# A change to a kernel

A Trainium2 kernel in Tile for eight cores. Each change is traced through the code before it is run; then its result is given, and at the end why.

## The inputs

From the reference program:

~~~python
D_MODEL = 1024
BATCH = 1
SEQ = 1024
DEPTH = 2
GRID_W = 64
CTX_LEN = 256
HEAD_DIM = 64
ROPE_THETA = 10000.0
EPS = 1e-6
ATTN_SCALE = HEAD_DIM ** -0.5
Q_BLOCK = 128
ATT_WIDTH = D_MODEL // 2
ATT_HEADS = ATT_WIDTH // HEAD_DIM
ATT_KV_HEADS = ATT_HEADS // 4
ATT_GROUP = ATT_HEADS // ATT_KV_HEADS
ATT_KV_WIDTH = ATT_KV_HEADS * HEAD_DIM
POOL_WINDOWS = (2, 4, 8, 16)
POOL_WIDTH = D_MODEL // 4
POOL_GROUP_DIM = POOL_WIDTH // len(POOL_WINDOWS)
NA_WIDTH = D_MODEL // 4
NA_HEADS = NA_WIDTH // HEAD_DIM
NA_KH_MAX = 8
NA_KW = 16
MIX_WIDTH = ATT_WIDTH + POOL_WIDTH + NA_WIDTH
IN_SPLITS = (ATT_WIDTH, ATT_KV_WIDTH, ATT_KV_WIDTH, ATT_WIDTH,
             POOL_WIDTH, POOL_WIDTH,
             NA_WIDTH, NA_WIDTH, NA_WIDTH, NA_WIDTH)
IN_OFFSETS = tuple(int(o) for o in np.cumsum((0,) + IN_SPLITS))
IN_WIDTH = IN_OFFSETS[-1]
SPLIT_POINTS = IN_OFFSETS[1:-1]
kernel_name = "hybrid_parallel_heads_diffusion_block"
_drawn_inputs = setup_float32
def setup_float32(seed: int = 0) -> dict:
    key = jax.random.key(0)
    ks = jax.random.split(key, 16)
    f32 = jnp.float32
    n = lambda k, shape: jax.random.normal(k, shape, f32)
    return {
        "x": n(ks[0], (BATCH, SEQ, D_MODEL)),
        "c": n(ks[1], (BATCH, D_MODEL)),
        "ctx": n(ks[2], (BATCH, CTX_LEN, D_MODEL)),
        "c_ctx": n(ks[3], (D_MODEL,)),
        "norm_gain": 1.0 + 0.02 * n(ks[4], (DEPTH, D_MODEL)),
        "w_mod": 0.5 * D_MODEL ** -0.5 * n(ks[5], (DEPTH, D_MODEL, 3 * D_MODEL)),
        "b_mod": 0.02 * n(ks[6], (DEPTH, 3 * D_MODEL)),
        "w_in": D_MODEL ** -0.5 * n(ks[7], (DEPTH, D_MODEL, IN_WIDTH)),
        "att_q_gain": 1.0 + 0.02 * n(ks[8], (DEPTH, HEAD_DIM)),
        "att_k_gain": 1.0 + 0.02 * n(ks[9], (DEPTH, HEAD_DIM)),
        "pool_w": POOL_GROUP_DIM ** -0.5 * n(ks[10], (DEPTH, len(POOL_WINDOWS), POOL_GROUP_DIM, POOL_GROUP_DIM)),
        "pool_scale": 1.0 + 0.02 * n(ks[11], (DEPTH, POOL_WIDTH)),
        "na_q_gain": 1.0 + 0.02 * n(ks[12], (DEPTH, HEAD_DIM)),
        "na_k_gain": 1.0 + 0.02 * n(ks[13], (DEPTH, HEAD_DIM)),
        "na_rpb": 0.1 * n(ks[14], (DEPTH, NA_HEADS, 2 * NA_KH_MAX - 1, 2 * NA_KW - 1)),
        "w_out": MIX_WIDTH ** -0.5 * n(ks[15], (DEPTH, MIX_WIDTH, D_MODEL)),
    }
def setup_float32(seed=0):
    import zlib
    import numpy as np
    out = dict(_drawn_inputs(seed))
    spreads = {}
    factors = {'ctx': 5.203,
     'norm_gain': 8.0,
     'b_mod': 4.77,
     'att_q_gain': 8.0,
     'att_k_gain': 8.0,
     'pool_scale': 8.0,
     'na_q_gain': 8.0,
     'na_k_gain': 8.0,
     'na_rpb': 28.187}
    for name, (base, spread) in spreads.items():
        noise = np.random.default_rng([zlib.crc32(name.encode()), seed]).standard_normal(out[name].shape)
        drawn = base * np.exp(spread * noise) if base else spread * noise
        out[name] = __import__('jax').numpy.asarray(drawn.astype(out[name].dtype))
    for name, factor in factors.items():
        out[name] = (out[name] * factor).astype(out[name].dtype)
    return out
def setup_inputs():
    return {k: jnp.asarray(v).astype(jnp.bfloat16) for k, v in setup_float32(0).items()}
~~~

## The kernel

This version passes the check below.

~~~python
from contextlib import ExitStack
import numpy as np
import concourse.bass as bass
import concourse.tile as tile
from concourse import mybir
F32 = mybir.dt.float32
F16 = mybir.dt.float16
BF = mybir.dt.bfloat16
ACT = mybir.ActivationFunctionType
ALU = mybir.AluOpType
AX = mybir.AxisListType
GROUPS = [list(range(8))]
EPS = 1e-6
NEG = -30000.0
MARGIN = 512
SHIFT = 434
RAWN = SHIFT + 186 + 3 * 465 + 9 * 31 + 64
RPB = 4 * 15 * 31
def input_shard_spec():
    c = ("core_a", "core_b", "hbm")
    return {
        "x": (None, c, None),
        "ctx": (None, c, None),
        "w_mod": (None, None, c),
        "b_mod": (None, c),
    }
def const_table():
    t = np.zeros((128, 512), np.float16)
    t[:, 0:128] = np.eye(128)
    for b in range(2):
        t[64 * b:64 * b + 64, 128 + 64 * b:192 + 64 * b] = 1.0
    for m in range(128):
        if m % 32 < 16:
            t[m + 16, 256 + m] = -1.0
        else:
            t[m - 16, 256 + m] = 1.0
    t[:, 384:512] = np.eye(128)[::-1]
    return t
def core_table():
    t = np.zeros((8, 128, 1280), np.float32)
    d = np.arange(128)
    inv = 10000.0 ** (-((d % 16).astype(np.float64)) / 16.0)
    for c in range(8):
        tok = 128 * c + np.arange(128)
        row, col = tok // 64, tok % 64
        pos = np.where(((d % 64) < 32)[:, None], row[None, :], col[None, :])
        ang = pos * inv[:, None]
        t[c, :, 0:128] = np.cos(ang)
        t[c, :, 128:160] = 1.0
        t[c, :, 160:288] = np.sin(ang)
        for j in range(2):
            for half in range(2):
                w = (2, 4, 8, 16)[2 * j + half]
                ps = slice(64 * half, 64 * half + 64)
                for n, base, seq, off in ((128, 128 * c, 1024, 0), (32, 32 * c, 256, 128)):
                    g = base + np.arange(n)
                    lo = np.maximum(g - w // 2, 0)
                    hi = np.minimum(g + w // 2 - 1, seq - 1)
                    t[c, ps, 320 + 160 * j + off:320 + 160 * j + off + n] = 1.0 / (hi - lo + 1)
        s = min(max(c - 2, 0), 3)
        r = 2 * c + np.arange(128) // 64
        qc = np.arange(128) % 64
        r0 = np.clip(r - 4, 0, 8)
        c0 = np.clip(qc - 8, 0, 48)
        kr = 2 * s + np.arange(640) // 64
        kc = np.arange(640) % 64
        ok = ((kr[None, :] >= r0[:, None]) & (kr[None, :] < r0[:, None] + 8)
              & (kc[None, :] >= c0[:, None]) & (kc[None, :] < c0[:, None] + 16))
        t[c, :, 640:1280] = np.where(ok, 0.0, NEG)[::-1]
    return t.astype(np.float16)
def kernel(tc, ins, outs):
    nc = tc.nc
    with ExitStack() as es:
        Kernel(tc, nc, ins, outs, es).run()
def weave(*lists):
    n = max(len(x) for x in lists)
    done = [0] * len(lists)
    for i in range(n):
        for k, x in enumerate(lists):
            to = (i + 1) * len(x) // n
            for f in x[done[k]:to]:
                f()
            done[k] = to
class Kernel:
    def __init__(self, tc, nc, ins, outs, es):
        self.tc, self.nc, self.ins, self.outs = tc, nc, ins, outs
        self.p = es.enter_context(tc.sbuf_pool(name="per", bufs=1))
        self.w = es.enter_context(tc.sbuf_pool(name="wts", bufs=1))
        self.t = es.enter_context(tc.sbuf_pool(name="tmp", bufs=2))
        self.ps = es.enter_context(tc.psum_pool(name="ps", bufs=1))
    def sm(self, shape, dt=F32):
        return self.ps.tile(shape, dt, name="sm", tag="sm", bufs=3)
    def st(self, shape=(128, 512), dt=F32):
        return self.ps.tile(list(shape), dt, name="st", tag="st", bufs=4)
    def ot(self, shape):
        return self.ps.tile(shape, F32, name="ot", tag="ot", bufs=1)
    def mm(self, out, l, r, start=True, stop=True, skip=False):
        return self.nc.tensor.matmul(out, lhsT=l, rhs=r, start=start, stop=stop, skip_group_check=skip)
    def after(self, inst, dep, sync=True):
        cls = mybir.DependencyClass.Sync if sync else mybir.DependencyClass.NoSync
        self.tc.add_manual_dep(inst.ins, dep.ins.name, mybir.DependencyInfo(cls, mybir.DependencyReason.DATA), reason="order of loads")
    def load_w(self, W, l, names, dep=None):
        nc, w = self.nc, self.w
        wi = self.ins["w_in"][l].rearrange("(j p) n -> p j n", p=128)
        wo = self.ins["w_out"][l]
        span = {"kva": (512, 768), "nk": (2048, 2304), "nv": (2304, 2560), "nq": (1792, 2048), "zb": (1280, 1792), "aq": (0, 512), "ag": (768, 1280), "ng": (2560, 2816)}
        for name in names:
            if name == "o":
                o = w.tile([128, 8, 1024], BF, name="wo", tag="wo")
                ds = [nc.sync.dma_start(out=o[0:64, 0:4, :], in_=wo[0:256, :].rearrange("(i p) n -> p i n", p=64)),
                      nc.sync.dma_start(out=o[64:128, 0:4, :], in_=wo[256:512, :].rearrange("(i p) n -> p i n", p=64)),
                      nc.sync.dma_start(out=o[:, 4:8, :], in_=wo[512:1024, :].rearrange("(j p) n -> p j n", p=128))]
            else:
                a, b = span[name]
                o = w.tile([128, 8, b - a], BF, name=name, tag=name)
                ds = [nc.sync.dma_start(out=o[:], in_=wi[:, :, a:b])]
            W[name] = o
            if dep is not None:
                for d in ds:
                    self.after(d, dep)
    def run(self):
        eng = mybir.EngineType
        with self.tc.manual_schedule(engines={eng.PE, eng.DVE, eng.Activation, eng.Pool}):
            self.body()
    def body(self):
        nc, tc, ins, p = self.nc, self.tc, self.ins, self.p
        nc.scalar.preload_act_table_set("natural_log_exp_and_others")
        CC = p.tile([128, 2, 8], BF, name="CC")
        XN = p.tile([128, 1024], BF, name="XN", tag="XN")
        CN = p.tile([32, 1024], BF, name="CN", tag="CN")
        SRa = p.tile([22, 128], BF, name="SRa")
        SRb = p.tile([12, 128], BF, name="SRb")
        IB = p.tile([128, 128], BF, name="IB")
        self.IB = IB
        CT = p.tile([128, 512], F16, name="CT")
        nc.sync.dma_start(out=IB[:], in_=nc.inline_tensor(np.eye(128).astype(mybir.dt.np(BF)), name="identb")[:, :])
        nc.scalar.dma_start(out=CN[:], in_=ins["ctx"][0])
        nc.gpsimd.dma_start(out=CC[:, 1, :], in_=ins["c_ctx"].rearrange("(p j) -> p j", j=8))
        nc.sync.dma_start(out=XN[:], in_=ins["x"][0])
        nc.scalar.dma_start(out=CC[:, 0, :], in_=ins["c"][0].rearrange("(p j) -> p j", j=8))
        WM = []
        wm = p.tile([128, 8, 512], BF, name="wm0", tag="wm0")
        nc.sync.dma_start(out=wm[:, :, 0:384], in_=ins["w_mod"][0].rearrange("(p j) n -> p j n", j=8))
        WM.append(wm)
        nc.scalar.dma_start(out=SRa[16:22, :], in_=ins["b_mod"].rearrange("l (j p) -> (l j) p", p=128))
        nc.scalar.dma_start(out=CT[:], in_=nc.inline_tensor(const_table(), name="constt")[:, :])
        nc.gpsimd.dma_start(out=SRa[0:16, :], in_=ins["norm_gain"].rearrange("l (j p) -> (l j) p", p=128))
        nc.gpsimd.dma_start(out=SRb[0:4, :], in_=ins["pool_scale"].rearrange("l (j p) -> (l j) p", p=128))
        for i, n in enumerate(("att_q_gain", "att_k_gain", "na_q_gain", "na_k_gain")):
            nc.gpsimd.dma_start(out=SRb[4 + 2 * i:6 + 2 * i, :].rearrange("l (t d) -> l t d", t=2),
                                in_=ins[n][:, :].unsqueeze(1).to_broadcast([2, 2, 64]))
        self.I16, self.BO, self.ROT = CT[:, 0:128], CT[:, 128:256], CT[:, 256:384]
        self.ONE = p.tile([128, 128], BF, name="ONE")
        nc.vector.memset(self.ONE[:], 1.0)
        self.J16 = CT[:, 384:512]
        pid = nc.partition_id()
        self.pid = pid
        self.s = (pid >= 3) + (pid >= 4) + (pid >= 5)
        ctab = nc.inline_tensor(core_table(), name="coret")
        TB = p.tile([128, 1280], F16, name="TB")
        self.COS, self.SIN, self.INV, self.MASK = TB[:, 0:160], TB[:, 160:320], TB[:, 320:640], TB[:, 640:1280]
        W = {}
        self.load_w(W, 0, ["kva"])
        self.epsb = p.tile([128, 1], F32, name="epsb")
        nc.vector.memset(self.epsb[:], EPS)
        self.forty = p.tile([128, 1], F32, name="forty")
        nc.vector.memset(self.forty[:], 40.0)
        self.setup_bufs()
        SC0 = p.tile([128, 2, 8], F32, name="SC0")
        SC = p.tile([128, 8, 2], F16, name="SC")
        nc.scalar.activation(SC0[:], CC[:], ACT.Exp, scale=-1.0)
        nc.vector.tensor_scalar_add(SC0[:], SC0[:], 1.0)
        nc.vector.reciprocal(SC0[:], SC0[:])
        nc.vector.tensor_mul(SC[:].rearrange("p j v -> p v j"), CC[:], SC0[:])
        XT = p.tile([128, 8, 160], F32, name="XT")
        self.XT = XT
        sqs = []
        for g in range(2):
            q = self.st([128, 4, 256], BF)
            for jj in range(4):
                j = 4 * g + jj
                nc.tensor.transpose(q[:, jj, 0:128], XN[:, 128 * j:128 * j + 128], IB[:])
                nc.tensor.transpose(q[:, jj, 128:160], CN[:, 128 * j:128 * j + 128], IB[0:32, 0:32])
            nc.vector.tensor_copy(XT[:, 4 * g:4 * g + 4, :], q[:, :, 0:160])
            sq = self.t.tile([128, 4, 160], BF, name="sqs", bufs=2)
            nc.scalar.activation(sq[:], q[:, :, 0:160], ACT.Square)
            sqs.append(sq)
        SM = p.tile([128, 34], F32, name="SM")
        pt = self.sm([128, 22], BF)
        nc.tensor.transpose(pt[:], SRa[:], IB[0:22, 0:22])
        nc.vector.tensor_copy(SM[:, 0:22], pt[:])
        self.SM = SM
        MG = [self.mod(0, WM[0], SC)]
        self.after(nc.sync.dma_start(out=TB[:], in_=ctab[bass.ds(pid, 1)].rearrange("o p f -> (o p) f")), self.mp)
        self.load_w(W, 0, ["nk", "aq", "nq", "nv", "zb"], self.mp)
        self.SSQ = self.ot([128, 160])
        for j in range(8):
            self.mm(self.SSQ[:], self.ONE[:], sqs[j // 4][:, j % 4, :], j == 0, j == 7)
        pt = self.sm([128, 12], BF)
        nc.tensor.transpose(pt[:], SRb[:], IB[0:12, 0:12])
        nc.vector.tensor_copy(SM[:, 22:34], pt[:])
        nc.vector.tensor_scalar_mul(SM[:, 26:28], SM[:, 26:28], 0.125)
        nc.vector.tensor_scalar_mul(SM[:, 30:32], SM[:, 30:32], 0.125)
        MG.append(None)
        self.W1 = {}
        for l in range(2):
            self.layer(l, W if l == 0 else self.W1, MG, WM, SC)
        self.final()
    def mod(self, l, wm, SC):
        nc, tc, p = self.nc, self.tc, self.p
        q = self.sm([128, 3, 2])
        for cc in range(3):
            for j in range(8):
                self.mm(q[:, cc, :], wm[:, j, cc * 128:cc * 128 + 128], SC[:, j, :], j == 0, j == 7)
        MP = p.tile([128, 6], F32, name=f"MP{l}")
        self.mp = nc.vector.tensor_add(MP[:].rearrange("p (c v) -> p c v", v=2), q[:],
                             self.SM[:, 16 + 3 * l:19 + 3 * l].unsqueeze(2).to_broadcast([128, 3, 2]))
        MG = p.tile([128, 8, 6], F32, name=f"MG{l}")
        with tc.collective(replica_groups=GROUPS, shared_outs=[MG[:]], sems=1, stream=f"m{l}") as cc:
            inc = cc.remote_dma_broadcast_einops(MG[:], MP[:], remote_sem=cc.sems[0], repeat="R p f -> S p R f")
            cc.wait_inc(cc.sems[0], inc, acquire=[MG[:]])
        return MG
    def rstd(self, out, q, n, shape):
        nc = self.nc
        ln = self.t.tile(shape, F32, name="ln" + str(shape[1]))
        nc.scalar.activation(ln[:], q, ACT.Ln, scale=1.0 / n, bias=self.epsb[:, 0:1])
        nc.scalar.activation(out, ln[:], ACT.Exp, scale=-0.5)
    def setup_bufs(self):
        nc, p = self.nc, self.p
        self.KA = [p.tile([128, 8, 160], F16, name=f"KA{i}") for i in range(2)]
        self.QA = [p.tile([128, 4, 128], F16, name=f"QA{i}") for i in range(2)]
        self.QC = [p.tile([128, 4, 32], F16, name=f"QC{i}") for i in range(2)]
        self.KC = [p.tile([128, 256], F16, name=f"KC{i}") for i in range(2)]
        self.KN = [p.tile([128, 2, 896], F16, name=f"KN{i}") for i in range(2)]
        self.QZ = [p.tile([128, 2, 160], F16, name=f"QZ{i}") for i in range(2)]
        self.QM = [p.tile([128, 2, 160], F16, name=f"QM{i}") for i in range(2)]
        for k in range(2):
            o = slice(64, 128) if k == 0 else slice(0, 64)
            for T in (self.KA, self.KC):
                nc.gpsimd.memset(T[k][o], 1.0)
            for T in (self.QA, self.QC, self.QZ, self.QM):
                nc.vector.memset(T[k][o], 0.0)
        self.KP = p.tile([128, 3, 160], F16, name="KP")
        self.VP = p.tile([128, 6, 65], F16, name="VP")
        self.VPc = p.tile([32, 6, 65], F16, name="VPc")
        nc.vector.memset(self.VP[:, :, 64:65], 1.0)
        nc.vector.memset(self.VPc[:, :, 64:65], 1.0)
        self.KG = p.tile([128, 8, 2, 160], F16, name="KG")
        self.VG = p.tile([128, 8, 6, 65], F16, name="VG")
        self.VN = p.tile([128, 5, 4, 65], F16, name="VN")
        self.VC = p.tile([128, 2, 6, 65], F16, name="VC")
        self.Z = p.tile([128, 2, 192], F32, name="Z")
        self.ZE = p.tile([128, 2, 32], F16, name="ZE")
        self.ZG = p.tile([128, 10, 64], F16, name="ZG")
        nc.vector.memset(self.ZG[:, 0, :], 0.0)
        nc.vector.memset(self.ZG[:, 9, :], 0.0)
        self.Vd = [nc.dram_tensor(f"vctx{l}", [256, 390], F16) for l in range(2)]
        PW = p.tile([128, 2, 2, 128], BF, name="PW")
        nc.vector.memset(PW[:], 0.0)
        self.PW = PW
        z = p.tile([1, MARGIN], BF, name="zrow")
        nc.vector.memset(z[:], 0.0)
        self.zrow = z
    def load_small(self):
        nc = self.nc
        for k in range(2):
            nc.gpsimd.memset(self.KN[k][slice(64, 128) if k == 0 else slice(0, 64)], 1.0)
        PW, z = self.PW, self.zrow
        pw = self.ins["pool_w"].rearrange("l (j t) i o -> t i (l j) o", t=2)
        for h in range(2):
            nc.gpsimd.dma_start(out=PW[64 * h:64 * h + 64, :, :, 64 * h:64 * h + 64].rearrange("p l j o -> p (l j) o"), in_=pw[h])
        wd = 2 * MARGIN + 2 * RPB
        self.scr = nc.dram_tensor("rpbs", [1, wd], BF)
        nc.gpsimd.dma_start(out=self.scr[:, 0:MARGIN], in_=z[:])
        nc.gpsimd.dma_start(out=self.scr[:, MARGIN + 2 * RPB:wd], in_=z[:])
        nc.gpsimd.dma_start(out=self.scr[:, MARGIN:MARGIN + 2 * RPB],
                            in_=self.ins["na_rpb"].rearrange("l h a b -> (l h a b)").unsqueeze(0))
    def load_bias(self, dep):
        nc, p = self.nc, self.p
        self.RAW = []
        for l in range(2):
            raw = p.tile([128, RAWN], BF, name=f"braw{l}")
            src = bass.AP(tensor=self.scr, offset=MARGIN + l * RPB + 6 * 31 - 48 - SHIFT, ap=[[31, 2], [1, 64], [1, RAWN]])
            self.after(nc.sync.dma_start(out=raw[:], in_=src), dep)
            self.RAW.append(raw)
    def bias(self, l):
        nc = self.nc
        B = self.p.tile([128, 4, 640], F16, name=f"BIAS{l}")
        e = (self.s - self.pid) * 62 + SHIFT
        r = self.RAW[l]
        for h in range(4):
            win = r[:, bass.ds(e + h * 465, 9 * 31 + 64)]
            src = bass.AP(tensor=win.tensor, offset=win.offset, ap=[win.ap[0], [31, 10], [1, 64]])
            nc.gpsimd.tensor_add(B[:, h, :].rearrange("p (a b) -> p a b", b=64), src, self.MASK.rearrange("p (a b) -> p a b", b=64))
        return B
    def layer(self, l, W, MG, WM, SC):
        nc, tc, p, t = self.nc, self.tc, self.p, self.t
        SM, XT = self.SM, self.XT
        ctxq = l == 0
        TW = 160 if ctxq else 128
        mg = MG[l][:].rearrange("p r (c v) -> p (r c) v", v=2)
        rs = t.tile([128, 160], F32, name="rsx", bufs=1)
        self.rstd(rs[:], self.SSQ[:], 1024, [128, 160])
        Aa = t.tile([128, 8, 2], F32, name="Aa", bufs=1)
        nc.vector.scalar_tensor_tensor(Aa[:], mg[:, 8:16, :], 1.0, SM[:, 8 * l:8 * l + 8].unsqueeze(2).to_broadcast([128, 8, 2]),
                                       op0=ALU.add, op1=ALU.mult)
        H = p.tile([128, 8, 160], F16, name="H")
        if l == 1:
            nc.gpsimd.memset(self.QA[0][64:65], 0.0)
            nc.gpsimd.memset(self.QA[1][0:1], 0.0)
        hn = t.tile([128, 8, 160], F32, name="G", tag="G", bufs=1)
        hc = t.tile([128, 8, 32], F32, name="hc", bufs=1)
        bc = lambda a: a.unsqueeze(2).to_broadcast([128, 4, 32])
        for g in range(2):
            js = slice(4 * g, 4 * g + 4)
            nc.gpsimd.tensor_mul(hc[:, js, :], XT[:, js, 128:160], bc(Aa[:, js, 1]))
        for g in range(4):
            js = slice(2 * g, 2 * g + 2)
            nc.vector.tensor_mul(hn[:, js, 0:128], XT[:, js, 0:128], rs[:, 0:128].unsqueeze(1).to_broadcast([128, 2, 128]))
        rsb = rs[:, 128:160].unsqueeze(1).to_broadcast([128, 4, 32])
        for g in range(2):
            js = slice(4 * g, 4 * g + 4)
            nc.gpsimd.tensor_mul(hc[:, js, :], hc[:, js, :], rsb)
            nc.gpsimd.tensor_add(H[:, js, 128:160], hc[:, js, :], bc(mg[:, js, 1]))
        for j in range(8):
            if j % 2:
                nc.scalar.activation(H[:, j, 0:128], hn[:, j, 0:128], ACT.Identity, scale=Aa[:, j, 0:1], bias=mg[:, j, 0:1])
            else:
                nc.vector.tensor_scalar(H[:, j, 0:128], hn[:, j, 0:128], Aa[:, j, 0:1], mg[:, j, 0:1], op0=ALU.mult, op1=ALU.add)
        def proj(out, wt, tw):
            for j in range(8):
                self.mm(out, wt(j), H[:, j, 0:tw], j == 0, j == 7)
        def proj2(out, w, i, tw):
            for j in range(8):
                for k in range(2):
                    c0 = 64 * i + 256 * k
                    self.mm(out[64 * k:64 * k + 64], w[:, j, c0:c0 + 64], H[:, j, 0:tw], j == 0, j == 7)
        def qknorm(raw, q, tag, sh):
            sq = t.tile([128] + sh, BF, name="sq" + tag, bufs=1)
            nc.scalar.activation(sq[:], raw, ACT.Square)
            f = sq[:].rearrange("p b c f -> p (b c) f") if len(sh) == 3 else sq[:]
            qf = [q[:, b, c, :] for b in range(sh[0]) for c in range(sh[1])] if len(sh) == 3 else [q[:, c, :] for c in range(sh[0])]
            for c, o in enumerate(qf):
                self.mm(o, self.BO, f[:, c, :])
            r = t.tile([128] + sh, F32, name="rs" + tag, bufs=1)
            nc.scalar.activation(r[:], q, ACT.Ln, scale=1.0 / 64, bias=self.epsb[:, 0:1])
            nc.scalar.activation(r[:], r[:], ACT.Exp, scale=-0.5)
            return r
        gcol = {n: SM[:, 26 + 2 * i + l:27 + 2 * i + l] for i, n in enumerate(("aq", "ak", "nq", "nk"))}
        lo, hi, full = slice(0, 64), slice(64, 128), slice(0, 128)
        KA, QA, KN, QZ, QM, QC, KC = self.KA, self.QA, self.KN, self.QZ, self.QM, self.QC, self.KC
        souts = [KA[0][lo], KA[1][hi], self.KG[:], self.VG[:], self.ZG[:, 1:9, :]]
        with tc.collective(replica_groups=GROUPS, shared_outs=souts + [self.Vd[l][:, :]], sems=6, stream=f"l{l}") as cc:
            sem = cc.sems
            qn = t.tile([128, 2, 2, TW], F16, name="qn", bufs=1)
            t1 = t.tile([128, 2, 2, TW], F16, name="rt1", bufs=1)
            t2 = t.tile([128, 2, 2, TW], F16, name="rt2", bufs=1)
            cb = self.COS.unsqueeze(1).to_broadcast([128, 2, 160])[:, :, 0:TW]
            sb = self.SIN.unsqueeze(1).to_broadcast([128, 2, 160])[:, :, 0:TW]
            qq = [self.st([128, 3, 160]) for b in range(2)]
            qs = [self.st([128, 3, 160]) for b in range(2)]
            gate_loads = []
            def q_chunk(b, c):
                if c < 2:
                    proj2(qq[b][:, c, 0:TW], W["aq"], 2 * b + c, TW)
                else:
                    proj(qq[b][:, 2, 0:TW], lambda j: W["nq"][:, j, 128 * b:128 * b + 128], TW)
            def q_norm(b):
                r = qknorm(qq[b][:, :, 0:TW], qs[b][:, :, 0:TW], "q%d" % b, [3, TW])
                gate_loads.append(nc.vector.scalar_tensor_tensor(qn[:, b], qq[b][:, 0:2, 0:TW], gcol["aq"], r[:, 0:2], op0=ALU.mult, op1=ALU.mult))
                nc.vector.tensor_mul(t1[:, b], qn[:, b], cb)
                for k, rows in ((0, lo), (1, hi)):
                    nc.vector.scalar_tensor_tensor(QZ[k][rows, b, 0:TW], qq[b][rows, 2, 0:TW], gcol["nq"][rows], r[rows, 2],
                                                   op0=ALU.mult, op1=ALU.mult)
            def q_rope(b):
                q = self.sm([128, 2, 160])
                for c in range(2):
                    self.mm(q[:, c, 0:TW], self.ROT, qn[:, b, c])
                nc.vector.tensor_mul(t2[:, b], q[:, :, 0:TW], sb)
                for k, rows in ((0, lo), (1, hi)):
                    nc.vector.tensor_add(QA[k][rows, 2 * b:2 * b + 2, :], t1[rows, b, :, 0:128], t2[rows, b, :, 0:128])
            kq = self.sm([128, 1, 160])
            proj(kq[:, 0, :], lambda j: W["kva"][:, j, 0:128], 160)
            kq2 = self.ot([128, 2, 160])
            proj(kq2[:, 0, :], lambda j: W["nk"][:, j, 0:128], 160)
            ks = self.sm([128, 1, 160])
            r = qknorm(kq[:], ks[:], "k", [1, 160])
            proj(kq2[:, 1, :], lambda j: W["nk"][:, j, 128:256], 160)
            q_chunk(0, 0)
            kn = t.tile([128, 160], F16, name="kn", bufs=1)
            nc.vector.scalar_tensor_tensor(kn[:], kq[:, 0, :], gcol["ak"], r[:, 0, :], op0=ALU.mult, op1=ALU.mult)
            kr = self.sm([128, 160])
            self.mm(kr[:], self.ROT, kn[:])
            k1 = t.tile([128, 160], F16, name="kt1", bufs=1)
            k2 = t.tile([128, 160], F16, name="kt2", bufs=1)
            nc.vector.tensor_mul(k1[:], kn[:], self.COS)
            nc.vector.tensor_mul(k2[:], kr[:], self.SIN)
            kadd = nc.vector.tensor_add(self.KP[:, 0, :], k1[:], k2[:])
            i0 = cc.remote_dma_broadcast_einops(KA[0][lo], self.KP[lo, 0, :], remote_sem=sem[0], repeat="R p f -> S p R f")
            i1 = cc.remote_dma_broadcast_einops(KA[1][hi], self.KP[hi, 0, :], remote_sem=sem[1], repeat="R p f -> S p R f")
            q_chunk(0, 1)
            ks = self.sm([128, 2, 160])
            r = qknorm(kq2[:], ks[:], "n", [2, 160])
            nc.vector.scalar_tensor_tensor(self.KP[:, 1:3, :], kq2[:], gcol["nk"], r[:], op0=ALU.mult, op1=ALU.mult)
            i2 = cc.remote_dma_broadcast_einops(self.KG[:], self.KP[:, 1:3, :], remote_sem=sem[2], repeat="R p c f -> S p R c f")
            q_chunk(0, 2)
            q_chunk(1, 0)
            q_norm(0)
            if l == 0:
                self.load_w(W, 0, ["ag", "ng"], gate_loads[0])
            q_chunk(1, 1)
            q_chunk(1, 2)
            vx = self.ot([128, 384])
            for j in range(8):
                self.mm(vx[:, 0:128], H[:, j, 0:128], W["kva"][:, j, 128:256], j == 0, j == 7)
            q_norm(1)
            for j in range(8):
                self.mm(vx[:, 128:384], H[:, j, 0:128], W["nv"][:, j, :], j == 0, j == 7)
            q_rope(0)
            vadd = nc.vector.tensor_copy(self.VP[:, :, 0:64], vx[:].rearrange("p (h d) -> p h d", d=64))
            i3 = cc.remote_dma_broadcast_einops(self.VG[:].rearrange("p r h d -> p r (h d)"), self.VP[:].rearrange("p h d -> p (h d)"),
                                                remote_sem=sem[3], repeat="R p f -> S p R f")
            if l == 0:
                self.load_small()
                self.load_bias(vadd)
            vc = self.sm([32, 384])
            for j in range(8):
                self.mm(vc[:, 0:128], H[:, j, 128:160], W["kva"][:, j, 128:256], j == 0, j == 7)
            q_rope(1)
            for j in range(8):
                self.mm(vc[:, 128:384], H[:, j, 128:160], W["nv"][:, j, :], j == 0, j == 7)
            nc.scalar.copy(self.VPc[:, :, 0:64], vc[:].rearrange("p (h d) -> p h d", d=64))
            i4 = cc.remote_dma_broadcast_einops(self.Vd[l][:, :], self.VPc[:].rearrange("p h d -> p (h d)"),
                                                remote_sem=sem[4], repeat="R p f -> S (R p) f")
            zq = self.ot([128, 2, 160])
            for c in range(2):
                proj(zq[:, c, 0:TW], lambda j: W["zb"][:, j, 128 * c:128 * c + 128], TW)
            Z = self.Z
            zo = self.ZE[:].rearrange("p c (a b) -> p c a b", b=8)
            nc.vector.tensor_copy(zo[:, :, 0:2, :], zq[:, :, 0:128].rearrange("p c (a b) -> p c a b", b=8)[:, :, 0:16:15, :])
            if ctxq:
                nc.vector.tensor_copy(zo[:, :, 2:4, :], zq[:, :, 128:160].rearrange("p c (a b) -> p c a b", b=8)[:, :, 0:4:3, :])
            nc.scalar.copy(Z[:, :, 8:136], zq[:, :, 0:128])
            if ctxq:
                nc.scalar.copy(Z[:, :, 152:184], zq[:, :, 128:160])
            i5 = cc.remote_dma_broadcast_einops(self.ZG[:, 1:9, :], self.ZE[:].rearrange("p c f -> p (c f)"), remote_sem=sem[5],
                                                repeat="R p f -> S p R f")
            cc.wait_inc(sem[0], i0, acquire=[KA[0][lo]])
            cc.wait_inc(sem[1], i1, acquire=[KA[1][hi]])
            cc.wait_inc(sem[2], i2, acquire=[self.KG[:]])
            cc.wait_inc(sem[3], i3, acquire=[self.VG[:]])
            cc.wait_inc(sem[4], i4, acquire=[self.Vd[l][:, :]])
            cc.wait_inc(sem[5], i5, acquire=[self.ZG[:, 1:9, :]])
        s = self.s
        for k, rows in ((0, lo), (1, hi)):
            kcc = nc.gpsimd.tensor_copy(KC[k][rows, :].rearrange("p (r f) -> p r f", r=8), KA[k][rows, :, 128:160])
        for k, rows in ((0, lo), (1, hi)):
            nc.gpsimd.tensor_copy(KN[k][rows, :, 0:640].rearrange("p c (r f) -> p r c f", r=5),
                                  self.KG[rows, bass.ds(s, 5), :, 0:128])
            nc.gpsimd.tensor_copy(KN[k][rows, :, 640:896].rearrange("p c (r f) -> p r c f", r=8),
                                  self.KG[rows, :, :, 128:160])
        vcd = nc.sync.dma_start(out=self.VC[:].rearrange("p c h d -> p c (h d)"), in_=self.Vd[l][:, :].rearrange("(c p) f -> p c f", p=128))
        if l == 0:
            self.load_w(W, 0, ["o"], vcd)
            wm = p.tile([128, 8, 384], BF, name="wm1")
            self.after(nc.sync.dma_start(out=wm[:], in_=self.ins["w_mod"][1].rearrange("(p j) n -> p j n", j=8)), vcd)
            WM.append(wm)
            self.load_w(self.W1, 1, ["kva", "nk", "aq", "nq", "nv", "zb", "ag", "ng"], vcd)
        G = t.tile([128, 8, 160], F32, name="G", tag="G", bufs=1)
        GE = t.tile([128, 8, 160], F32, name="GE", bufs=1)
        SG = t.tile([128, 8, 160], BF, name="SG", bufs=1)
        gq = {}
        def gate(c):
            if c % 3 == 0:
                gq[c // 3] = self.st([128, 3, 160])
            o = gq[c // 3][:, c % 3, 0:TW]
            if c < 4:
                proj2(o, W["ag"], c, TW)
            elif c < 6:
                proj(o, lambda j: W["zb"][:, j, 256 + 128 * (c - 4):384 + 128 * (c - 4)], TW)
            else:
                proj(o, lambda j: W["ng"][:, j, 128 * (c - 6):128 * (c - 6) + 128], TW)
        def gate_evac(b):
            n = 3 if b < 2 else 2
            nc.scalar.activation(GE[:, 3 * b:3 * b + n, 0:TW], gq[b][:, 0:n, 0:TW], ACT.Relu, bias=self.forty[:, 0:1])
            nc.scalar.copy(G[:, 3 * b:3 * b + n, 0:TW], gq[b][:, 0:n, 0:TW])
        def silu():
            g, e = G[:, :, 0:TW], GE[:, :, 0:TW]
            return [lambda: nc.scalar.activation(e, e, ACT.Exp, scale=-1.0, bias=self.forty[:, 0:1]),
                    lambda: nc.scalar.activation(e, e, ACT.Ln, bias=1.0),
                    lambda: nc.scalar.activation(e, e, ACT.Exp, scale=-1.0),
                    lambda: nc.gpsimd.tensor_mul(SG[:, :, 0:TW], g, e)]
        if ctxq:
            for b in range(2):
                for k, rows in ((0, lo), (1, hi)):
                    nc.gpsimd.tensor_add(QC[k][rows, 2 * b:2 * b + 2, :], t1[rows, b, :, 128:160], t2[rows, b, :, 128:160])
        for k, rows in ((0, lo), (1, hi)):
            nc.gpsimd.tensor_copy(QM[k][rows, :, 0:TW], QZ[k][rows, :, 0:TW])
        nc.gpsimd.tensor_copy(self.VN[:], self.VG[:, bass.ds(s, 5), 2:6, :])
        if l == 0:
            self.BIAS = [self.bias(0)]
        self.B = self.BIAS[l]
        MIX = t.tile([128, 8, 160], BF, name="MIX", bufs=1)
        self.SG, self.MIX = SG, MIX
        self.ON = t.tile([128, 4, 2, 64], F16, name="ON", bufs=1)
        m0, aug0 = self.att_max(0)
        m1, aug1 = self.att_max(1)
        mn, augn = self.na_max()
        A = self.att_pv(0)
        S = silu()
        weave(m0, [lambda c=c: gate(c) for c in range(6)])
        gate_evac(0)
        weave(m1[:2])
        aug0()
        gate_evac(1)
        gate(6)
        gate(7)
        gate_evac(2)
        pool_out = self.pool_branch(l, Z, SG, MIX, ctxq)
        if l == 0:
            self.BIAS.append(self.bias(1))
        weave(m1[2:], A[:3] + S[:1] + A[3:5] + S[1:2] + A[5:7])
        aug1()
        weave(mn[:3], A[7:] + S[2:])
        A = self.att_pv(1)
        C = self.ctx_attention(SG, MIX) if ctxq else []
        weave(mn[3:], A[:7], C[:3])
        augn()
        weave(A[7:], C[3:])
        pool_out()
        if l == 0:
            MG[1] = self.mod(1, WM[1], SC)
        q = self.sm([128, 4, 128], F16)
        for i in range(4):
            nc.tensor.transpose(q[:, i, :], self.ON[:, i].rearrange("p k d -> p (k d)"), self.I16)
        nc.vector.tensor_mul(MIX[:, 0:4, 0:128], q[:], SG[:, 0:4, 0:128])
        y = []
        def out_mm(n, order, first, last):
            if n % 3 == 0 and first:
                y.append(self.sm([128, 3, 160]))
            for a, j in enumerate(order):
                self.mm(y[n // 3][:, n % 3, 0:TW], W["o"][:, j, 128 * n:128 * n + 128], MIX[:, j, 0:TW],
                        first and n % 3 == 0 and a == 0, last and a == len(order) - 1, skip=True)
        self.na_attention(SG, MIX, [lambda n=n: out_mm(n, (4, 5, 0, 1, 2, 3), True, False) for n in range(6)])
        if l == 0:
            self.SSQ = self.ot([128, 160])
            yc = t.tile([128, 8, 32], F32, name="yc", bufs=1)
        else:
            self.XO = p.tile([128, 8, 128], BF, name="XO", tag="XN")
        for n in range(6):
            out_mm(n, (6, 7), False, True)
        for n in range(6, 8):
            out_mm(n, (4, 5, 0, 1, 2, 3, 6, 7), True, True)
        for n0 in (0, 3, 6):
            m = min(3, 8 - n0)
            yb = y[n0 // 3]
            if l == 0:
                nc.scalar.copy(yc[:, n0:n0 + m, :], yb[:, 0:m, 128:160])
                nc.gpsimd.tensor_mul(yc[:, n0:n0 + m, :], yc[:, n0:n0 + m, :], mg[:, 16 + n0:16 + n0 + m, 1].unsqueeze(2).to_broadcast([128, m, 32]))
                nc.gpsimd.tensor_add(XT[:, n0:n0 + m, 128:160], XT[:, n0:n0 + m, 128:160], yc[:, n0:n0 + m, :])
            for i in range(m):
                n = n0 + i
                dst = self.XO[:, n, :] if l == 1 else XT[:, n, 0:128]
                nc.vector.scalar_tensor_tensor(dst, yb[:, i, 0:128], mg[:, 16 + n, 0:1], XT[:, n, 0:128], op0=ALU.mult, op1=ALU.add)
        if l == 0:
            for n0 in (0, 3, 6):
                m = min(3, 8 - n0)
                sq = t.tile([128, 3, 160], BF, name="sqx", bufs=2)
                nc.scalar.activation(sq[:, 0:m, :], XT[:, n0:n0 + m, :], ACT.Square)
                for i in range(m):
                    self.mm(self.SSQ[:], self.ONE[:], sq[:, i, :], n0 + i == 0, n0 + i == 7)
        if l == 0:
            self.load_w(self.W1, 1, ["o"])
    def att_max(self, k):
        nc, t = self.nc, self.t
        mrow = (slice(64, 65), slice(0, 1))[k]
        QA, KA = self.QA[k], self.KA[k]
        MX = t.tile([128, 4, 3], F32, name="MX", bufs=2)
        NM = t.tile([128, 4], F16, name="NM", bufs=2)
        def half(i, h):
            q = self.sm([128, 512])
            self.mm(q[:], QA[:, i, :], KA[:, 4 * h:4 * h + 4, 0:128])
            nc.vector.tensor_reduce(MX[:, i, h:h + 1], q[:], axis=AX.X, op=ALU.max)
        def ctx(ip):
            q = self.sm([128, 2, 256])
            for ii in range(2):
                self.mm(q[:, ii, :].rearrange("p (r f) -> p r f", f=32), QA[:, 2 * ip + ii, :], KA[:, :, 128:160])
            nc.vector.tensor_reduce(MX[:, 2 * ip:2 * ip + 2, 2:3], q[:], axis=AX.X, op=ALU.max)
        def negmax():
            nc.vector.tensor_reduce(NM[:], MX[:], axis=AX.X, op=ALU.max, negate=True)
        def aug():
            q = self.sm([128, 4, 128])
            for i in range(4):
                self.mm(q[mrow, i, :], NM[:, i:i + 1], self.I16)
            nc.scalar.copy(QA[mrow], q[mrow])
        u = [lambda i=i, h=h: half(i, h) for i in range(4) for h in range(2)]
        return u + [lambda: ctx(0), lambda: ctx(1), negmax], aug
    def att_pv(self, k):
        nc, t = self.nc, self.t
        QA, KA, KC = self.QA[k], self.KA[k], self.KC[k]
        O = self.ot([128, 4, 65])
        PT = []
        def score(cp):
            P = t.tile([128, 2, 512], F16, name="PT", bufs=3)
            for b in range(2):
                S = self.st()
                ch = 2 * cp + b
                lt = KA[:, ch, 0:128] if ch < 8 else KC[:, 128 * (ch - 8):128 * (ch - 8) + 128]
                self.mm(S[:], lt, QA[:])
                nc.scalar.activation(P[:, b, :], S[:], ACT.Exp)
            PT.append(P)
        def pv(cp):
            for b in range(2):
                ch = 2 * cp + b
                v = self.VG[:, ch, k, :] if ch < 8 else self.VC[:, ch - 8, k, :]
                for i in range(4):
                    self.mm(O[:, i, :], PT[cp][:, b, 128 * i:128 * i + 128], v, ch == 0 and i == 0, ch == 9, skip=True)
        def norm():
            rc = t.tile([128, 4], F32, name="rc")
            nc.vector.reciprocal(rc[:], O[:, :, 64])
            nc.vector.tensor_mul(self.ON[:, :, k, :], O[:, :, 0:64], rc[:].unsqueeze(2).to_broadcast([128, 4, 64]))
        u = [lambda: score(0)]
        for cp in range(1, 5):
            u += [lambda cp=cp: score(cp), lambda cp=cp: pv(cp - 1)]
        return u + [lambda: pv(4), norm]
    def pool_branch(self, l, Z, SG, MIX, ctxq):
        nc, t = self.nc, self.t
        pid = self.pid
        ze = self.ZG[:].rearrange("p r (c f) -> p r c f", c=2)
        nc.gpsimd.tensor_copy(Z[:, :, 0:8], ze[:, bass.ds(pid, 1), :, 8:16].rearrange("p o c f -> p (o c) f"))
        nc.gpsimd.tensor_copy(Z[:, :, 136:144], ze[:, bass.ds(pid + 2, 1), :, 0:8].rearrange("p o c f -> p (o c) f"))
        if ctxq:
            nc.gpsimd.tensor_copy(Z[:, :, 144:152], ze[:, bass.ds(pid, 1), :, 24:32].rearrange("p o c f -> p (o c) f"))
            nc.gpsimd.tensor_copy(Z[:, :, 184:192], ze[:, bass.ds(pid + 2, 1), :, 16:24].rearrange("p o c f -> p (o c) f"))
        S = [t.tile([128, 2, 192], F32, name=f"S{i}", bufs=1) for i in range(4)]
        nc.gpsimd.tensor_add(S[0][:, :, 1:192], Z[:, :, 0:191], Z[:, :, 1:192])
        nc.gpsimd.tensor_add(S[1][:, :, 2:191], S[0][:, :, 1:190], S[0][:, :, 3:192])
        nc.gpsimd.tensor_add(S[2][:, 1, 4:189], S[1][:, 1, 2:187], S[1][:, 1, 6:191])
        nc.gpsimd.tensor_add(S[3][:, 1, 8:185], S[2][:, 1, 4:181], S[2][:, 1, 12:189])
        PL = t.tile([128, 2, 160], F16, name="PL", bufs=1)
        PF = t.tile([128, 2, 160], F32, name="PF", bufs=1)
        inv = self.INV.rearrange("p (c f) -> p c f", c=2)
        spans = [(8, 0, 128)] + ([(152, 128, 32)] if ctxq else [])
        for zo, o, n in spans:
            for c in range(2):
                for h in range(2):
                    rows = slice(64 * h, 64 * h + 64)
                    nc.gpsimd.tensor_mul(PF[rows, c, o:o + n], S[2 * c + h][rows, c, zo:zo + n], inv[rows, c, o:o + n])
            nc.gpsimd.tensor_sub(PL[:, :, o:o + n], PF[:, :, o:o + n], Z[:, :, zo:zo + n])
        tw = 160 if ctxq else 128
        def finish():
            q = self.sm([128, 2, 160])
            for c in range(2):
                self.mm(q[:, c, 0:tw], self.PW[:, l, c, :], PL[:, c, 0:tw])
            for c in range(2):
                nc.vector.scalar_tensor_tensor(MIX[:, 4 + c, 0:tw], q[:, c, 0:tw], self.SM[:, 22 + 2 * l + c:23 + 2 * l + c],
                                               SG[:, 4 + c, 0:tw], op0=ALU.mult, op1=ALU.mult)
        return finish
    def ctx_attention(self, SG, MIX):
        nc, t = self.nc, self.t
        QC, KC, KN, QZ, QM = self.QC, self.KC, self.KN, self.QZ, self.QM
        rows2 = (slice(0, 64), slice(64, 128))
        mrow = (slice(64, 65), slice(0, 1))
        NC = t.tile([128, 3], F16, name="NCm", bufs=1)
        P1 = t.tile([128, 2, 2, 128], F16, name="P1", bufs=1)
        P2 = t.tile([128, 4, 2, 32], F16, name="P2", bufs=1)
        OC = t.tile([128, 2, 2, 64], F16, name="OC", bufs=1)
        rc = t.tile([128, 3], F32, name="rcc", bufs=1)
        def maxes():
            q = self.sm([128, 2, 256])
            for k in range(2):
                self.mm(q[:, k, :], QC[k][:].rearrange("p i f -> p (i f)"), KC[k][:])
            nc.vector.tensor_reduce(NC[:, 0:2], q[:], axis=AX.X, op=ALU.max, negate=True)
            q = self.sm([128, 256])
            for h in range(4):
                self.mm(q[32 * h:32 * h + 32, :], QZ[h % 2][:, h // 2, 128:160], KN[h % 2][:, h // 2, 640:896])
            nc.vector.tensor_reduce(NC[:, 2:3], q[:], axis=AX.X, op=ALU.max, negate=True)
        def augs():
            for k in range(2):
                q = self.sm([128, 2, 128])
                self.mm(q[mrow[k], 0, :], NC[:, k:k + 1], self.I16)
                self.mm(q[mrow[k], 1, :], NC[:, 2:3], self.I16)
                nc.vector.tensor_copy(QC[k][mrow[k]], q[mrow[k], 0, :].rearrange("p (i f) -> p i f", i=4))
                nc.vector.tensor_copy(QM[k][mrow[k], :, 128:160],
                                      q[mrow[k], 1, :].rearrange("p (j t f) -> p j t f", j=2, t=2)[:, :, k, :])
        def score1():
            q = self.sm([128, 2, 2, 128])
            for k in range(2):
                for c in range(2):
                    self.mm(q[:, k, c, :], KC[k][:, 128 * c:128 * c + 128], QC[k][:])
            nc.scalar.activation(P1[:], q[:], ACT.Exp)
        def score2():
            q = self.sm([128, 4, 2, 32])
            for h in range(4):
                for c in range(2):
                    self.mm(q[:, h, c, :], KN[h % 2][:, h // 2, 640 + 128 * c:768 + 128 * c], QM[h % 2][:, h // 2, 128:160])
            nc.scalar.activation(P2[:], q[:], ACT.Exp)
        def pv1():
            O = self.sm([128, 2, 65])
            for k in range(2):
                for c in range(2):
                    self.mm(O[:, k, :], P1[:, k, c, :], self.VC[:, c, k, :], c == 0, c == 1)
            nc.vector.reciprocal(rc[:, 0:2], O[:, :, 64])
            nc.vector.tensor_mul(OC[:, 0], O[:, :, 0:64], rc[:, 0:2].unsqueeze(2).to_broadcast([128, 2, 64]))
        def pv2():
            O = self.sm([128, 65])
            for h in range(4):
                for c in range(2):
                    self.mm(O[32 * h:32 * h + 32, :], P2[:, h, c, :], self.VC[:, c, 2 + h, :], c == 0, c == 1)
            nc.vector.reciprocal(rc[:, 2:3], O[:, 64:65])
            for d in range(2):
                nc.vector.tensor_scalar_mul(OC[:, 1, d, :], O[:, 0:64], rc[:, 2:3])
        def mix():
            q = self.sm([128, 2, 128], F16)
            for a in range(2):
                nc.tensor.transpose(q[:, a, :], OC[:, a].rearrange("p k d -> p (k d)"), self.I16)
            nc.vector.tensor_mul(MIX[:, 0:4, 128:160], q[:, 0, :].rearrange("p (i f) -> p i f", i=4), SG[:, 0:4, 128:160])
            for k in range(2):
                nc.vector.tensor_mul(MIX[rows2[k], 6:8, 128:160], q[rows2[k], 1, :].rearrange("p (j t f) -> p j t f", j=2, t=2)[:, :, k, :],
                                     SG[rows2[k], 6:8, 128:160])
        return [maxes, augs, score1, score2, pv1, pv2, mix]
    def na_max(self):
        nc, t = self.nc, self.t
        KN, QZ, QM, B = self.KN, self.QZ, self.QM, self.B
        mrow = (slice(64, 65), slice(0, 1))
        MX = t.tile([128, 4, 2], F32, name="MXN", bufs=1)
        NM = t.tile([128, 4], F16, name="NMN", bufs=1)
        def first(h):
            k, j = h % 2, h // 2
            q = self.sm([128, 512])
            self.mm(q[:], QZ[k][:, j, 0:128], KN[k][:, j, 0:512], True, False)
            self.mm(q[:], self.J16, B[:, h, 0:512], False, True)
            nc.vector.tensor_reduce(MX[:, h, 0:1], q[:], axis=AX.X, op=ALU.max)
        def second(h):
            k, j = h % 2, h // 2
            q = self.sm([128, 384])
            self.mm(q[:], QZ[k][:, j, 0:128], KN[k][:, j, 512:896], True, False, skip=True)
            self.mm(q[:, 0:128], self.J16, B[:, h, 512:640], False, True, skip=True)
            nc.vector.tensor_reduce(MX[:, h, 1:2], q[:], axis=AX.X, op=ALU.max)
        def negmax():
            nc.vector.tensor_reduce(NM[:], MX[:], axis=AX.X, op=ALU.max, negate=True)
        def aug():
            for k in range(2):
                q = self.sm([128, 2, 128])
                for j in range(2):
                    self.mm(q[mrow[k], j, :], NM[:, 2 * j + k:2 * j + k + 1], self.I16)
                nc.scalar.copy(QM[k][mrow[k], :, 0:128], q[mrow[k]])
        return [f for h in range(4) for f in (lambda h=h: first(h), lambda h=h: second(h))] + [negmax], aug
    def na_attention(self, SG, MIX, fill):
        nc, t = self.nc, self.t
        KN, QZ, QM, B = self.KN, self.QZ, self.QM, self.B
        O = self.ot([128, 4, 65])
        PT = []
        def score(h):
            k, j = h % 2, h // 2
            S = [self.st(), self.st()]
            for c in range(7):
                o = S[c // 4][:, 128 * (c % 4):128 * (c % 4) + 128]
                self.mm(o, KN[k][:, j, 128 * c:128 * c + 128], QM[k][:, j, 0:128], True, c >= 5)
                if c < 5:
                    self.mm(o, B[:, h, 128 * c:128 * c + 128], self.J16, False, True)
            P = t.tile([128, 2, 512], F16, name="PT", bufs=3)
            P = P[:].rearrange("p b f -> p (b f)")
            nc.scalar.activation(P[:, 0:512], S[0][:], ACT.Exp)
            nc.scalar.activation(P[:, 512:896], S[1][:, 0:384], ACT.Exp)
            PT.append(P)
        def pv(h):
            for c in range(7):
                v = self.VN[:, c, h, :] if c < 5 else self.VC[:, c - 5, 2 + h, :]
                self.mm(O[:, h, :], PT[h][:, 128 * c:128 * c + 128], v, c == 0, c == 6)
        score(0)
        score(1)
        fill[0]()
        for h in range(2, 4):
            pv(h - 2)
            score(h)
            fill[h - 1]()
        pv(2)
        pv(3)
        rc = t.tile([128, 4], F32, name="rcn", bufs=1)
        nc.vector.reciprocal(rc[:], O[:, :, 64])
        ON = t.tile([128, 4, 64], F16, name="ONN", bufs=1)
        nc.vector.tensor_mul(ON[:], O[:, :, 0:64], rc[:].unsqueeze(2).to_broadcast([128, 4, 64]))
        for f in fill[3:]:
            f()
        q = self.st([128, 2, 128], F16)
        for j in range(2):
            nc.tensor.transpose(q[:, j, :], ON[:, 2 * j:2 * j + 2].rearrange("p k d -> p (k d)"), self.I16)
        nc.vector.tensor_mul(MIX[:, 6:8, 0:128], q[:], SG[:, 6:8, 0:128])
    def final(self):
        nc, tc, p = self.nc, self.tc, self.p
        YO = p.tile([128, 1024], BF, name="YO", tag="CN")
        OG = [(self.w, self.p)[h].tile([128, 8, 512], BF, name=f"OG{h}", tag=("aq", "wm0")[h]) for h in range(2)]
        out = self.outs[0][0].rearrange("(r p) f -> p r f", p=128)
        with tc.collective(replica_groups=GROUPS, shared_outs=[OG[0][:], OG[1][:]], sems=2, stream="out") as cc:
            incs = []
            for h in range(2):
                q = self.sm([128, 4, 128], BF)
                for j in range(4):
                    nc.tensor.transpose(q[:, j, :], self.XO[:, 4 * h + j, :], self.IB[:])
                c0 = 512 * h
                nc.scalar.copy(YO[:, c0:c0 + 512], q[:].rearrange("p a b -> p (a b)"))
                incs.append(cc.remote_dma_broadcast_einops(OG[h][:], YO[:, c0:c0 + 512], remote_sem=cc.sems[h],
                                                           repeat="R p f -> S p R f"))
            for h in range(2):
                c0 = 512 * h
                cc.wait_inc(cc.sems[h], incs[h], acquire=[OG[h][:]])
        for h in range(2):
            c0 = 512 * h
            nc.sync.dma_start(out=out[:, :, c0:c0 + 512], in_=OG[h][:])
~~~

## The check

Each version is built for the chip and then run in the instruction-level simulator with its race detector on. The run must end, and the outputs must be finite and agree with the reference within bounds. A version can fail by a data race, a semaphore race, a deadlock, NaN or inf, wrong values, a read of memory that it has not written, or a refusal by the build. The simulator fills memory that was never written with NaN and refuses most reads of bytes that still belong to an earlier tile. Tile gives a tile its slot at its first write; tiles of one tag take their slots in the order in which the code first writes them, while other ready work may be reordered; a deadlock over slots is found when the kernel is built.

## Change 1, to the kernel above

~~~diff
--- before.py
+++ after.py
@@ -3,6 +3,7 @@
 import concourse.bass as bass
 import concourse.tile as tile
 from concourse import mybir
+from concourse.replica_groups import get_cc_xor_peer_info
 F32 = mybir.dt.float32
 F16 = mybir.dt.float16
 BF = mybir.dt.bfloat16
@@ -789,22 +790,30 @@
         nc.vector.tensor_mul(MIX[:, 6:8, 0:128], q[:], SG[:, 6:8, 0:128])
     def final(self):
         nc, tc, p = self.nc, self.tc, self.p
-        YO = p.tile([128, 1024], BF, name="YO", tag="CN")
-        OG = [(self.w, self.p)[h].tile([128, 8, 512], BF, name=f"OG{h}", tag=("aq", "wm0")[h]) for h in range(2)]
+        YO = [p.tile([128, 256], BF, name=f"YO{h}") for h in range(4)]
+        OG = [self.w.tile([128, 8, 256], BF, name=f"OG{h}", tag=("kva", "nk", "nv", "nq")[h]) for h in range(4)]
+        for h in range(4):
+            q = self.st([128, 2, 128], BF)
+            for j in range(2):
+                nc.tensor.transpose(q[:, j, :], self.XO[:, 2 * h + j, :], self.IB[:])
+            nc.scalar.copy(YO[h][:], q[:].rearrange("p a b -> p (a b)"))
         out = self.outs[0][0].rearrange("(r p) f -> p r f", p=128)
-        with tc.collective(replica_groups=GROUPS, shared_outs=[OG[0][:], OG[1][:]], sems=2, stream="out") as cc:
-            incs = []
-            for h in range(2):
-                q = self.sm([128, 4, 128], BF)
-                for j in range(4):
-                    nc.tensor.transpose(q[:, j, :], self.XO[:, 4 * h + j, :], self.IB[:])
-                c0 = 512 * h
-                nc.scalar.copy(YO[:, c0:c0 + 512], q[:].rearrange("p a b -> p (a b)"))
-                incs.append(cc.remote_dma_broadcast_einops(OG[h][:], YO[:, c0:c0 + 512], remote_sem=cc.sems[h],
-                                                           repeat="R p f -> S p R f"))
-            for h in range(2):
-                c0 = 512 * h
-                cc.wait_inc(cc.sems[h], incs[h], acquire=[OG[h][:]])
-        for h in range(2):
-            c0 = 512 * h
-            nc.sync.dma_start(out=out[:, :, c0:c0 + 512], in_=OG[h][:])
+        with tc.collective(replica_groups=GROUPS, shared_outs=[o[:] for o in OG], sems=4, stream="out") as cc:
+            for arm in tc.SwitchCoreId([mybir.EngineType.Pool]):
+                node = arm.node_id_4
+                me = arm.logical % 8
+                base = arm.logical - me
+                if me == 0:
+                    cc.wait_entry_barrier(synchronizes=[o[:] for o in OG])
+                    total = sum(get_cc_xor_peer_info(base + r, r, node_id_4=node).peer_dma_mask.bit_count() for r in range(1, 8))
+                    for h in range(4):
+                        cc.wait_inc(cc.sems[h], total, acquire=[OG[h][:]])
+                else:
+                    to = get_cc_xor_peer_info(arm.logical, me, node_id_4=node)
+                    for h in range(4):
+                        cc.remote_dma(OG[h][:, me, :], YO[h][:], remote_sem=cc.sems[h], pid=to.peer_pid,
+                                      routing_id=to.peer_routing_id, dma_engine_mask=to.peer_dma_mask)
+        for h in range(4):
+            c0 = 256 * h
+            nc.sync.dma_start(out=out[:, 0, c0:c0 + 256], in_=YO[h][:])
+            nc.sync.dma_start(out=out[:, 1:8, c0:c0 + 256], in_=OG[h][:, 1:8, :])
~~~

### Trace

1. The hunks in order.
   - Import: adds `get_cc_xor_peer_info`, a build-time helper for peer routing.
   - `YO`: one [128,1024] tile on tag "CN" becomes four [128,256] BF tiles in `p` under new names.
   - `OG`: two [128,8,512] tiles on "aq" and "wm0" become four [128,8,256] tiles in `w` on "kva", "nk", "nv", "nq".
   - Transposes: move before the collective, use `st` banks instead of `sm`, two transposes per tile.
   - Collective: 4 semaphores. The broadcast becomes a per-core switch on Pool: core 0 waits, cores 1 to 7 send into core 0.
   - Stores: each h now has two `nc.sync` DMAs, `out[:, 0, ...]` from `YO[h]` and `out[:, 1:8, ...]` from `OG[h][:, 1:8, :]`.

2. Transposes. For h=0, `q = self.st([128, 2, 128], BF)` takes 512 bytes of a 2 KiB bank; j=0 and j=1 read `self.XO[:, 0, :]` and `self.XO[:, 1, :]`. For h=2 the reads are XO 4 and 5; for h=3 they are 6 and 7. XO has 8 slices, all written by the last `scalar_tensor_tensor` loop of layer 1 (`dst = self.XO[:, n, :] if l == 1`). Four `st` tiles meet four slots, whose previous holders are read by exp activations and by the multiply into MIX before this point. The transpose keeps the input dtype BF, as the PSUM rules ask: unit step, even runs. `nc.scalar.copy` reads PSUM and writes SBUF, legal for ScalarE. This part closes.

3. Data placement. `YO[h]` holds, for 128 tokens of this core, output columns 256h to 256h+255, since slices 2h and 2h+1 are 128 features each. `c0 = 256 * h` gives 0, 256, 512, 768. The four column blocks cover 1024. Core 0's own rows are r=0, so `out[:, 0, ...]` from YO is right on core 0. Rows r=1..7 come from `OG[h][:, me, :]` with me=1..7. On core 0 every row has a source, and `OG[:, 0, :]`, which nobody writes, is not read.

4. Tag shapes. `span` gives kva 256, nk 256, nv 256 and nq 256 columns, so each tag is 8*256*2 = 4096 bytes. An OG tile is 8*256*2 = 4096 bytes. The earlier holders are the layer-1 weights loaded by `self.load_w(self.W1, 1, ["kva", ...])`, last read by the projections of layer 1. The slots fit.

5. Does the extra SBUF in `p` fit? YO adds 4*512 = 2048 bytes, while tag "CN" keeps its 2048 for the ctx tile and "wm0" keeps 8192.
   - Pool `per`: XN, CN, CC, SRa, SRb, IB and CT 5920; wm0 8192; ONE, TB, epsb, forty, SC0, SC 2920; XT, SM, MP, MG 5688; KA, QA, QC, KC 8704; KN, QZ, QM 9728; KP, VP, VPc 2520; KG, VG, VN, VC 15520; Z, ZE, ZG 2944; PW and zrow 2048; RAW 2*4716 = 9432; BIAS 10240; H 2560; wm1 6144. Sum 92560.
   - Pool `wts`: 4*4096 + 3*8192 + 4096 + 16384 = 61440.
   - Pool `tmp`: norm stage 10688; qknorm squares and factors 8640; qn, rt1, rt2, kn, kt1, kt2 4800; GE, SG, MIX, ON 11264; PT and small maxima 6288; pool branch 8064; ctx tiles 2068; na tiles 568; yc and sqx 2944. Sum 55324.
   - Total 209324, plus 2048 = 211372, plus about 410 of padding to 32-byte multiples = about 211780. The Trainium skill's SBUF page puts about 208 KiB, 212992 bytes, at the kernel's disposal. About 1.2 KB remains, so by this sum no refusal follows.

6. Semaphores on core 0. `total` sums `peer_dma_mask.bit_count()` over r = 1 to 7, the peer info of each sender towards core 0. A sender computes `get_cc_xor_peer_info(arm.logical, me, ...)`; with base + r = arm.logical and r = me the two calls match, so the same mask is counted. Each h has its own `cc.sems[h]`, written once by each of seven senders. No two transfers of different h share a semaphore. The increment per engine is inside the builder and is left out, so it is not guessed at. No fault is visible here.

7. Readiness of the receiver. Core 0 calls `cc.wait_entry_barrier(synchronizes=[o[:] for o in OG])`; the senders do not. Could a sender write into core 0's "kva" slot while core 0 still multiplies with the layer-1 kva weights? In the passing code no broadcast names a barrier either, so the sending calls seem to carry it inside; whether `cc.remote_dma` does is not printed. Layer 1's exchange also makes cores proceed near each other. This is left open, as an unseen line.

8. Now the stores, per core. They stand after the switch, outside any arm, so all eight cores run `nc.sync.dma_start(out=out[:, 1:8, c0:c0 + 256], in_=OG[h][:, 1:8, :])`. Who writes those bytes on core 3? The only writes of OG are the `cc.remote_dma` calls, and each goes to `to.peer_pid`, with peer distance `me`: core 3 xor 3 is core 0. Core 1 sends to 1 xor 1 = 0, core 7 to 7 xor 7 = 0. No transfer has any core but 0 as destination.

9. Does anything local fill OG on cores 1 to 7? The old call had `repeat="R p f -> S p R f"`, which filled every core's OG. That broadcast was removed together with both `cc.wait_inc` lines on those cores. There is no memset, and the only `acquire` is in the arm of core 0. For h=0 on core 3 the read covers seven 512-byte rows per partition, 3584 bytes, in the "kva" slot. What last stood there is the layer-1 kva weight tile, loaded by `load_w` under another name.

10. Consequence of step 9. `shared_outs` names OG as the collective's output, but that supplies no bytes. On cores 1 to 7 the stores read bytes that still belong to the earlier tile, which the simulator refuses. Were the read allowed, cores 1 to 7 would store weights in rows 1 to 7 and their own rows as row 0; whether only core 0's output is compared is not printed, and it does not affect the read.

11. Ranking. The read of unfilled OG on seven cores needs no special schedule: each h repeats it. The readiness question of step 7 is only possible and rests on an unseen call. Space is tight but sums below the limit. The forecast is that the run stops at a store from OG on a core other than 0, as a read of bytes left by the kva weights. The remaining chance of passing is that the check's tracking treats collective outputs as written on every core and that only core 0's output counts.

Verdict before the run: it reads memory that it has not written, or goes out of bounds (chance of passing: 27 in 100).

### Result

The version read memory that it had not written, or went out of bounds.

~~~text
concourse.bass_interp.WorkerFailure: Worker process crashed during simulation: 2 (exit code 1), 4 (exit code 1), 5 (exit code 1), 6 (exit code 1)
Worker 2 raised RuntimeError: Attempt to read data for sbuf tensor OG0_2251 (id: 201) accessed memory that's potentially conflicting with
- kva_585 (line 116, id: 84)
(The other workers' errors are in this exception's `raised`, and on stderr.)
~~~

## Trying a fix

Steps 8 to 10 found this: the message's read of OG0 conflicting with kva, on worker 2, is the store of `OG[h][:, 1:8, :]` with h=0 on a core that nobody sends to. Stores must run only on core 0, which alone receives rows.

~~~diff
--- before.py
+++ after.py
@@ -814,6 +814,8 @@
                         cc.remote_dma(OG[h][:, me, :], YO[h][:], remote_sem=cc.sems[h], pid=to.peer_pid,
                                       routing_id=to.peer_routing_id, dma_engine_mask=to.peer_dma_mask)
-        for h in range(4):
-            c0 = 256 * h
-            nc.sync.dma_start(out=out[:, 0, c0:c0 + 256], in_=YO[h][:])
-            nc.sync.dma_start(out=out[:, 1:8, c0:c0 + 256], in_=OG[h][:, 1:8, :])
+        for arm in tc.SwitchCoreId([mybir.EngineType.Pool]):
+            if arm.logical % 8 == 0:
+                for h in range(4):
+                    c0 = 256 * h
+                    nc.gpsimd.dma_start(out=out[:, 0, c0:c0 + 256], in_=YO[h][:])
+                    nc.gpsimd.dma_start(out=out[:, 1:8, c0:c0 + 256], in_=OG[h][:, 1:8, :])
~~~

Only core 0 now reads OG, after the join and, through `acquire=[OG[h][:]]`, after the announced counts, and each of its rows 1 to 7 has a sender. The stores sit on Pool, the engine the switch names. The space total is unchanged. Two risks remain: cores 1 to 7 leave their outputs unwritten, which fails if every core's output is compared, and the readiness question of step 7 was hidden until now. Both rest on unseen code. Chance of passing: 66 in 100.

The patched version passed the check.

The run confirms that the fault is cured, and that the check accepts cores 1 to 7 without any store to `out`; it ran no chip. "Stores must run only on core 0" is too broad: only the `OG` store has no local source elsewhere. Moving the `YO` stores was not tested alone, and all eight stores leave the sync queue for Pool. The `if me == 0:` arm was another possible place for the `OG` store, since a dependent inside an arm waits for that arm's count.

## Why change 1 failed

Most reads of bytes that still belong to an earlier tile are refused, as the message shows for this store; the rule comes from the check's description. Before the change each core's `OG` was filled by the broadcast with `repeat="R p f -> S p R f"`, and `cc.wait_inc` with `acquire=[OG[h][:]]` held the stores back on all eight cores.

On a chip (not run) cores 1 to 7 would store old weight bytes into rows 1 to 7 of `out`; whether their outputs are used is not printed, so harm is unclear.

The trace in hindsight. The forecast was right, and steps 8 to 10 decided it. Step 7 is unsupported in "In the passing code no broadcast names a barrier either, so the sending calls seem to carry it inside": the absence of a named barrier shows nothing about the sends, and step 7 leaves `cc.remote_dma` unprinted. The patched version keeps the same `cc.wait_entry_barrier` and sends, so the simulator accepts that readiness; for the chip it remains open. Step 5 is false in one number: the ctx tiles are 6 + 1024 + 512 + 512 + 12 = 2066 bytes, not 2068, which lowers its totals by 2 and changes nothing. That total is not settled beyond this: the version built and reached simulation, so space sufficed. Step 6 left out the builder's unseen increment, and the patched version passes with the same `total`.

To carry over. When a broadcast to all cores becomes a gather to one core, check every read of the receive buffer left outside the per-core switch: unless something else writes the buffer on the other cores, the read belongs in an arm that only the receiving core takes.
